# A change to a kernel

A Trainium2 kernel in Tile. Each change is traced through the code before it is run; then its result is given, and at the end why.

## The inputs

From the reference program:

~~~python
D_MODEL = 1024
BATCH = 1
SEQ = 256
DEPTH = 2
N_MIXERS = 2
SB_HEADS = 16
SB_HEAD_DIM = D_MODEL // SB_HEADS
Q_BLOCK = 128
RET_HEADS = 8
RET_QK_DIM = D_MODEL // RET_HEADS
RET_V_DIM = 2 * RET_QK_DIM
RET_CHUNK = 128
ROPE_BASE = 10000.0
N_EXPERTS = 16
N_GROUPS = 4
EXPERTS_PER_GROUP = N_EXPERTS // N_GROUPS
TOP_K = 2
D_EXPERT = D_MODEL // 2
N_SB = (DEPTH + 1) // 2
N_RET = DEPTH // 2
DEEPNORM_ALPHA = (2 * DEPTH) ** 0.25
DEEPNORM_BETA = (8 * DEPTH) ** -0.25
LN_EPS = 1e-5
kernel_name = "hybrid_stickbreak_retention_groupmoe"
_drawn_inputs = setup_inputs
def setup_inputs(seed: int = 0) -> dict:
    key = jax.random.key(seed)
    ks = jax.random.split(key, 20)
    D, F = D_MODEL, D_EXPERT
    nrm = jax.random.normal
    x = nrm(ks[0], (BATCH, SEQ, D), jnp.float32)
    c = nrm(ks[1], (BATCH, D), jnp.float32)
    positions = jnp.broadcast_to(jnp.arange(SEQ, dtype=jnp.int32)[None, :], (BATCH, SEQ))
    ada_w = nrm(ks[2], (DEPTH, 2, D, 3 * D), jnp.float32) * (0.5 * D ** -0.5)
    ada_b = nrm(ks[3], (DEPTH, 2, 3 * D), jnp.float32) * 0.02
    ln_g = 1.0 + 0.02 * nrm(ks[4], (DEPTH, 2, D), jnp.float32)
    ln_b = 0.02 * nrm(ks[5], (DEPTH, 2, D), jnp.float32)
    sb_col = jnp.concatenate([jnp.ones((2 * D,), jnp.float32), jnp.full((D,), DEEPNORM_BETA, jnp.float32)])
    sb_w_in = nrm(ks[6], (N_SB, D, 3 * D), jnp.float32) * (D ** -0.5) * sb_col
    sb_w_out = nrm(ks[7], (N_SB, D, D), jnp.float32) * (D ** -0.5) * DEEPNORM_BETA
    ret_col = jnp.concatenate([jnp.ones((2 * D,), jnp.float32), jnp.full((2 * D,), DEEPNORM_BETA, jnp.float32),
                               jnp.ones((2 * D,), jnp.float32)])
    ret_w_in = nrm(ks[8], (N_RET, D, 6 * D), jnp.float32) * (D ** -0.5) * ret_col
    ret_gn_g = 1.0 + 0.02 * nrm(ks[9], (N_RET, 2 * D), jnp.float32)
    ret_w_out = nrm(ks[10], (N_RET, 2 * D, D), jnp.float32) * ((2 * D) ** -0.5) * DEEPNORM_BETA
    router_w = nrm(ks[11], (D, N_EXPERTS), jnp.float32) * (D ** -0.5)
    router_b = nrm(ks[12], (N_EXPERTS,), jnp.float32) * 0.01
    moe_w_gate = nrm(ks[13], (DEPTH, N_EXPERTS, D, F), jnp.float32) * (D ** -0.5)
    moe_w_up = nrm(ks[14], (DEPTH, N_EXPERTS, D, F), jnp.float32) * (D ** -0.5) * DEEPNORM_BETA
    moe_w_down = nrm(ks[15], (DEPTH, N_EXPERTS, F, D), jnp.float32) * (F ** -0.5) * DEEPNORM_BETA
    return {"x": x, "c": c, "positions": positions, "ada_w": ada_w, "ada_b": ada_b,
            "ln_g": ln_g, "ln_b": ln_b, "sb_w_in": sb_w_in, "sb_w_out": sb_w_out,
            "ret_w_in": ret_w_in, "ret_gn_g": ret_gn_g, "ret_w_out": ret_w_out,
            "router_w": router_w, "router_b": router_b, "moe_w_gate": moe_w_gate,
            "moe_w_up": moe_w_up, "moe_w_down": moe_w_down}
def setup_inputs(seed=0):
    import zlib
    import numpy as np
    out = dict(_drawn_inputs(seed))
    spreads = {}
    factors = {'ret_gn_g': 20.059, 'router_b': 3.995}
    for name, (base, spread) in spreads.items():
        noise = np.random.default_rng([zlib.crc32(name.encode()), seed]).standard_normal(out[name].shape)
        drawn = base * np.exp(spread * noise) if base else spread * noise
        out[name] = __import__('jax').numpy.asarray(drawn.astype(out[name].dtype))
    for name, factor in factors.items():
        out[name] = (out[name] * factor).astype(out[name].dtype)
    return out
~~~

## The kernel

This version passes the check below.

~~~python
import math
from contextlib import ExitStack
import numpy as np
import concourse.bass as bass
import concourse.tile as tile
from concourse import mybir
from concourse._compat import with_exitstack
F32 = mybir.dt.float32
F32R = mybir.dt.float32r
BF16 = mybir.dt.bfloat16
I32 = mybir.dt.int32
AF = mybir.ActivationFunctionType
OP = mybir.AluOpType
AX = mybir.AxisListType
PSUM = bass.MemoryType.PSUM
TCARGS = {"schedule_with_timeline_sim": True}
P = 128
D = 1024
S = 256
NB = S // P
NK = D // P
DEPTH = 2
RH = 8
NE = 16
NG = 4
CAP = 64
ALPHA = (2 * DEPTH) ** 0.25
EPS = 1e-5
RQK = 128
BIG = 1e30
SLOTS = 9
STICK = {"wp": (4, 1024), "opu": (2, 512), "hB": (2, 2048), "E": (2, 512), "aux": (1, 640), "sb": (5, 768),
         "k4": (4, 1024), "qz": (2, 2048), "hA": (2, 2048), "wx": (1, 2048)}
RETEN = {"wp": (4, 1024), "opu": (2, 512), "hA": (2, 2048), "E": (2, 512), "og": (2, 1024), "hB": (2, 2048),
         "sg": (2, 1024), "v": (2, 1024), "rat": (4, 384), "rq": (1, 1024), "rk": (1, 1024), "ro1": (3, 512),
         "ro2": (2, 512)}
SPARSE = {"xn": (2, 1024), "xg": (3, 1024), "t2": (6, 512), "oneh": (2, 256), "pc": (1, 256), "pt": (2, 256),
          "wx": (9, 2048)}
BANKS = {"STICK": {"ps": 3, "po": 1, "pz": 1, "px": 1}, "RETEN": {"ps": 4, "po": 2, "pz": 1}, "SPARSE": {"ps": 8}}
def _const_arrays():
    i = np.arange(P)
    eye = np.eye(P, dtype=np.float32)
    negtri = np.where(i[:, None] >= i[None, :], -1.0, 0.0).astype(np.float32)
    strict = (i[:, None] < i[None, :]).astype(np.float32)
    incl = (i[:, None] <= i[None, :]).astype(np.float32)
    iota = np.broadcast_to(np.arange(1, CAP + 1, dtype=np.float32), (P, CAP))
    w4 = np.broadcast_to(np.arange(NG, 0, -1, dtype=np.float32), (P, NG))
    low = np.broadcast_to((np.arange(4)[None, :] < np.arange(4)[:, None]).astype(np.float32).reshape(1, 16), (P, 16))
    lg = np.log(1.0 - np.exp2(-5.0 - np.arange(RH, dtype=np.float64)))
    gp = np.exp(i[:, None] * lg)
    gm = np.exp(-i[:, None] * lg) * RQK ** -0.5
    gmx = np.exp((P - i[:, None]) * lg) * RQK ** -0.5
    invf = 1.0 / (np.float32(10000.0) ** (np.arange(0, RQK, 2, dtype=np.float32) / np.float32(RQK)))
    invf = np.broadcast_to(invf.astype(np.float32), (P, RQK // 2))
    hide = np.where(strict > 0, 0.0, -BIG).astype(np.float32)
    causal = np.concatenate([hide, np.zeros((P, P), np.float32), hide], 1)
    parts = {"eye": eye, "ones": np.ones((P, P)), "strict": strict, "incl": incl, "iota": iota, "low": low, "w4": w4,
             "gp": gp, "gp2": gp * gp, "gm": gm, "gmx": gmx, "invf": invf,
             "negtri": negtri, "mones": -np.ones((P, P)), "causal": causal}
    off, o = {}, 0
    for n, a in parts.items():
        off[n] = (o, o + a.shape[1])
        o += a.shape[1]
    return np.ascontiguousarray(np.concatenate([np.asarray(a, np.float32) for a in parts.values()], 1)), off
_CONST, _OFF = _const_arrays()
_KEPT = _OFF["negtri"][0]
@with_exitstack
def tile_trunk(ctx, tc, x, c, positions, ada_w, ada_b, ln_g, ln_b, sb_w_in, sb_w_out, ret_w_in, ret_gn_g,
               ret_w_out, router_w, router_b, moe_w_gate, moe_w_up, moe_w_down, const, out, mark=None):
    nc = tc.nc
    V, A, T, G, SY = nc.vector, nc.scalar, nc.tensor, nc.gpsimd, nc.sync
    mark = mark or (lambda s: None)
    cp = ctx.enter_context(tc.tile_pool(name="cp", bufs=1))
    wp = ctx.enter_context(tc.tile_pool(name="wp", bufs=SLOTS))
    mp = ctx.enter_context(tc.tile_pool(name="mp", bufs=2))
    state = {"n": 0}
    def nm(s):
        state["n"] += 1
        return f"{s}{state['n']}"
    def ps(shape=(P, 512), tag="ps"):
        return state["psum"].tile(list(shape), F32, tag=tag, name=nm(tag), bufs=state["banks"][tag])
    TAGS = {"hh": "hA", "hl": "hA", "oh": "hB", "ol": "hB", "wh": "wp", "wl": "wp", "kT": "k4", "v4": "k4",
            "hm": "opu", "rows": "sb", "cpad": "sb", "hT": "xg", "sphT": "xg", "hidT": "t2", "mosg": "t2", "moy": "t2", "moyh": "t2", "moyl": "t2",
            "dy": "t2", "spu": "t2"}
    def phase(name):
        leave()
        state["bufs"], state["banks"], state["name"] = globals()[name], BANKS[name], name
        state["open"] = [tc.tile_pool(name=nm("ph"), bufs=1, reuse_waits="tile"),
                         tc.tile_pool(name=nm("pp"), bufs=1, space=PSUM, reuse_waits="tile")]
        state["cur"], state["psum"] = [p.__enter__() for p in state["open"]]
        state["ring"] = ["w"] * SLOTS + ["wx"] * state["bufs"].get("wx", (0, 0))[0]
        state["at"] = 0
        for tag, (bufs, n) in state["bufs"].items():
            for _ in range(bufs):
                state["cur"].tile([P, n], F32, tag=tag, name=nm("lay"), bufs=bufs)
    def leave():
        for p in reversed(state.get("open", [])):
            p.__exit__(None, None, None)
        state["open"] = []
    def big(shape, name, dt=F32):
        tag = TAGS.get(name, name)
        return state["cur"].tile(list(shape), dt, tag=tag, name=nm(name), bufs=state["bufs"][tag][0])
    def tmp(shape, tag, bufs=2, dt=F32):
        return mp.tile(list(shape), dt, tag=tag, name=nm(tag), bufs=bufs)
    def keep(shape, name, dt=F32):
        return cp.tile(list(shape), dt, tag=name, name=name)
    def load(src):
        tag = state["ring"][state["at"] % len(state["ring"])]
        state["at"] += 1
        if tag == "wx":
            t = big([P, 4, 512], "wx")
        else:
            t = wp.tile([P, 4, 512], F32, tag="w", name=nm("w"))
        SY.dma_start(t, src.rearrange("(k p) f -> p k f", p=P))
        return t
    phase("STICK")
    xrows = x[0].rearrange("(b p) d -> p b d", p=P)
    outrows = out[0].rearrange("(b p) d -> p b d", p=P)
    con = keep([P, _KEPT], "con")
    SY.dma_start(con[:, 0:2 * P], const[:, 0:2 * P])
    C = {n: con[:, a:b] for n, (a, b) in _OFF.items() if b <= _KEPT}
    ident, ones = C["eye"], C["ones"]
    crow = tmp([8, P], "crow", 1)
    SY.dma_start(crow, c[0].rearrange("(k p) -> k p", p=P))
    rows = big([P, 2, P], "rows")
    SY.dma_start(rows[0:96, 0, :], ada_b.rearrange("l s (k p) -> (l s k) p", p=P))
    colp = ps()
    T.transpose(colp[:, 0:8], crow, ident[0:8, 0:8])
    cact = keep([P, NK], "cact")
    A.activation(cact, colp[:, 0:8], AF.Silu)
    cpad = big([P, NK, 32], "cpad")
    G.memset(cpad, 0.0)
    V.tensor_copy(cpad[:, :, 0:1], cact.unsqueeze(2))
    posi = keep([P, NB], "posi", I32)
    wr = keep([P, NK, NE], "wr")
    rb = keep([P, NE], "rb")
    counts = keep([P, 2, P], "counts", BF16)
    col = keep([P, 176], "col")
    def vectors():
        SY.dma_start(rows[0:32, 1, :], ln_g.rearrange("l s (k p) -> (l s k) p", p=P))
        SY.dma_start(rows[32:64, 1, :], ln_b.rearrange("l s (k p) -> (l s k) p", p=P))
        SY.dma_start(rows[64:80, 1, :], ret_gn_g[0].rearrange("(k p) -> k p", p=P))
        cq = ps()
        T.transpose(cq[:, 0:96], rows[0:96, 0, :], ident[0:96, 0:96])
        T.transpose(cq[:, 96:176], rows[0:80, 1, :], ident[0:80, 0:80])
        V.tensor_copy(col, cq[:, 0:176])
        SY.dma_start(con[:, 2 * P:_KEPT], const[:, 2 * P:_KEPT])
        SY.dma_start(posi, positions[0].rearrange("(b p) -> p b", p=P))
        SY.dma_start(wr, router_w.rearrange("(k p) e -> p k e", p=P))
        SY.dma_start(rb, router_b.rearrange("(o e) -> o e", o=1).to_broadcast([P, NE]))
        V.tensor_copy(counts[:, 0, :], C["strict"])
        V.tensor_copy(counts[:, 1, :], ones)
    def gcol(i):
        return col[:, 96 + 8 * i:104 + 8 * i]
    def bcol(i):
        return col[:, 128 + 8 * i:136 + 8 * i]
    def row_ps(cols):
        pt = ps()
        for q in range(4):
            T.matmul(pt[:, q * P:(q + 1) * P], cols[:, q:q + 1].to_broadcast([P, P]), ident,
                     start=(q == 0), stop=(q == 3))
        return pt
    trig = keep([P, 3, NB, 64], "trig")
    def rotary_tables():
        posf = tmp([P, NB], "posf", 1)
        V.tensor_copy(posf, posi)
        ang, nrev, r = [tmp([P, 64], f"ang{q}", 1) for q in range(3)]
        for b in range(NB):
            V.tensor_scalar(ang, C["invf"], posf[:, b:b + 1], None, op0=OP.mult)
            for w, sh in ((0, 0.25), (2, 0.0)):
                V.tensor_scalar(nrev, ang, 1.0 / (2.0 * math.pi), sh, op0=OP.mult, op1=OP.add)
                V.tensor_scalar(nrev, nrev, 12582912.0, None, op0=OP.add)
                V.tensor_scalar(nrev, nrev, -12582912.0, None, op0=OP.add)
                c1, c2 = 6.25, 17.0 / 512.0
                c3 = 2.0 * math.pi - c1 - c2
                V.scalar_tensor_tensor(r, nrev, -c1, ang, op0=OP.mult, op1=OP.add)
                V.scalar_tensor_tensor(r, nrev, -c2, r, op0=OP.mult, op1=OP.add)
                V.scalar_tensor_tensor(r, nrev, -c3, r, op0=OP.mult, op1=OP.add)
                if sh:
                    V.tensor_scalar(r, r, math.pi / 2.0, None, op0=OP.add)
                V.tensor_scalar(r, r, 3.1415925, -3.1415925, op0=OP.min, op1=OP.max)
                A.activation(trig[:, w, b, :], r, AF.Sin)
            V.tensor_scalar(trig[:, 1, b, :], trig[:, 2, b, :], -1.0, None, op0=OP.mult)
    sums = {}
    def ada_part(i, j, on_pe):
        l, s = divmod(i, 2)
        if i not in sums:
            sums[i] = tmp([P, 24], "sums", 3)
        e = big([P, 512], "E")
        o = ps() if on_pe else None
        for kt in range(2):
            wt = load(ada_w[l, s, kt * 512:(kt + 1) * 512, j * 512:(j + 1) * 512])
            for kk in range(4):
                k = 4 * kt + kk
                if on_pe:
                    T.matmul(o[32 * kk:32 * kk + 32, :], cpad[:, k, :], wt[:, kk, :], start=(kt == 0), stop=(kt == 1))
                elif k == 0:
                    V.tensor_scalar(e, wt[:, kk, :], cact[:, 0:1], None, op0=OP.mult)
                else:
                    V.scalar_tensor_tensor(e, wt[:, kk, :], cact[:, k:k + 1], e, op0=OP.mult, op1=OP.add)
        if on_pe:
            A.activation(e, o, AF.Copy)
        def rest():
            tp = ps([P, 4, P], "po" if state["name"] == "RETEN" else "ps")
            for q in range(4):
                T.matmul(tp[:, q, :], e[:, q * P:(q + 1) * P], ones, start=(q == 0), stop=(q == 3))
            V.tensor_tensor(sums[i][:, 4 * j:4 * j + 4], tp[:, :, 0],
                            col[:, 24 * i + 4 * j:24 * i + 4 * j + 4], op=OP.add)
            if j >= 2:
                V.tensor_scalar(sums[i][:, 4 * j:4 * j + 4], sums[i][:, 4 * j:4 * j + 4], 1.0, None, op0=OP.add)
        return rest
    def ada_mod(i):
        m2 = sums[i]
        if i == 0:
            return m2[:, 8:16], m2[:, 0:8]
        mod = tmp([P, 16], "mod", 2)
        V.tensor_tensor(mod[:, 8:16], gcol(i - 1), m2[:, 8:16], op=OP.mult)
        V.tensor_tensor(mod[:, 0:8], bcol(i - 1), m2[:, 8:16], op=OP.mult)
        V.tensor_tensor(mod[:, 0:8], mod[:, 0:8], m2[:, 0:8], op=OP.add)
        return mod[:, 8:16], mod[:, 0:8]
    def gate_row(i):
        gate = tmp([P, D], "gate", 1)
        for j in range(2):
            A.activation(gate[:, j * 512:(j + 1) * 512], row_ps(sums[i][:, 16 + 4 * j:20 + 4 * j]), AF.Copy)
        return gate
    todo, late = [], []
    def plan(i, js, on_pe=False):
        todo.extend((i, j, on_pe) for j in js)
    def fill(n=1):
        for _ in range(n):
            while late:
                late.pop(0)()
            if todo:
                late.append(ada_part(*todo.pop(0)))
    def urgent():
        return tc.high_priority(offset=1500)
    def flush():
        while todo or late:
            fill()
    def split_to(hi, lo, src):
        A.activation(hi, src, AF.Copy)
        return V.tensor_tensor(lo, src, hi, op=OP.subtract).ins
    def pieces(src):
        wt = load(src)
        for h in range(2):
            wh = big([P, 2, 512], "wh", F32R)
            wl = big([P, 2, 512], "wl", F32R)
            split_to(wh, wl, wt[:, 2 * h:2 * h + 2, :])
            for kk in range(2):
                yield 2 * h + kk, wh[:, kk, :], wl[:, kk, :]
    def mm3(dst, lh, ll, rh, rl, start, stop):
        T.matmul(dst, lh, rh, start=start, stop=False)
        T.matmul(dst, lh, rl, start=False, stop=False)
        state["mm"] = T.matmul(dst, ll, rh, start=False, stop=stop).ins
    def dense_tok(hh, hl, w, j, skew=False):
        out_ps = [ps() for _ in range(NB)]
        for kt in range(2):
            work = [(4 * kt + kk, wh, wl, b)
                    for kk, wh, wl in pieces(w[kt * 512:(kt + 1) * 512, j * 512:(j + 1) * 512]) for b in range(NB)]
            if skew and kt == 1:
                work.sort(key=lambda t: (t[3], t[0]))
            for k, wh, wl, b in work:
                mm3(out_ps[b], hh[:, k, b * P:(b + 1) * P], hl[:, k, b * P:(b + 1) * P], wh, wl,
                    k == 0, k == NK - 1)
        return out_ps
    def dense_feat(hh, hl, w, j):
        out_ps = [ps([P, 2, S]) for _ in range(2)]
        for kt in range(2):
            for kk, wh, wl in pieces(w[kt * 512:(kt + 1) * 512, j * 512:(j + 1) * 512]):
                k = 4 * kt + kk
                for m in range(4):
                    mm3(out_ps[m // 2][:, m % 2, :], wh[:, m * P:(m + 1) * P], wl[:, m * P:(m + 1) * P],
                        hh[:, k, :], hl[:, k, :], k == 0 and m % 2 == 0, k == NK - 1 and m % 2 == 1)
        return [out_ps[m // 2][:, m % 2, :] for m in range(4)]
    def transposed(src, k2):
        tp = ps([P, 2, S])
        for q in range(2):
            k = 2 * k2 + q
            for b in range(NB):
                T.transpose(tp[:, q, b * P:(b + 1) * P], src[b][:, k * P:(k + 1) * P], ident)
        return tp
    def shaped(dst, src, sc, sh, k):
        if k % 2:
            V.tensor_scalar(dst, src, sc[:, k:k + 1], sh[:, k:k + 1], op0=OP.mult, op1=OP.add)
        else:
            A.activation(dst, src, AF.Identity, scale=sc[:, k:k + 1], bias=sh[:, k:k + 1])
    def modulated(src, sc, sh):
        hh = big([P, NK, S], "hh", F32R)
        hl = big([P, NK, S], "hl", F32R)
        for k2 in range(NK // 2):
            tp = transposed(src, k2)
            h = big([P, 2, S], "hm")
            for q in range(2):
                shaped(h[:, q, :], tp[:, q, :], sc, sh, 2 * k2 + q)
            last = split_to(hh[:, 2 * k2:2 * k2 + 2, :], hl[:, 2 * k2:2 * k2 + 2, :], h)
        return hh, hl, last
    power = keep([P, 4], "power")
    G.memset(power, -0.5)
    def rstd_of(var, n):
        s = tmp([P, n], f"rs{n}")
        v = tmp([P, n], f"rv{n}")
        V.tensor_scalar(v, var, EPS, None, op0=OP.add)
        G.tensor_tensor(s, v, power[:, 0:n], op=OP.pow)
        u = tmp([P, n], f"ru{n}")
        V.tensor_tensor(u, s, s, op=OP.mult)
        V.tensor_tensor(u, u, v, op=OP.mult)
        V.tensor_scalar(u, u, -0.5, 1.5, op0=OP.mult, op1=OP.add)
        V.tensor_tensor(s, s, u, op=OP.mult)
        return s
    res = keep([P, NB, D], "res")
    def stats_tiles():
        return [tmp([P, 2, 6], f"st{b}", 1) for b in range(NB)]
    def accumulate(b, j, add, st):
        js = slice(j * 512, (j + 1) * 512)
        V.tensor_tensor(res[:, b, js], res[:, b, js], add, op=OP.add)
        if st:
            V.bn_stats(st[b][:, j, :], res[:, b, js])
    def moments(st, b):
        mv = tmp([P, 2], "mv")
        V.bn_aggr(mv, st[b])
        return mv[:, 0:1], rstd_of(mv[:, 1:2], 1)
    def norm(i, kind, st):
        mark(f"ln{i}")
        phase(kind)
        xn = []
        for b in range(NB):
            m, r = moments(st, b)
            t = big([P, D], "xn" if kind == "SPARSE" else "v")
            last = V.tensor_scalar(t, res[:, b, :], m, r, op0=OP.subtract, op1=OP.mult)
            xn.append(t)
        return xn, last.ins
    def affine(i, xn):
        for j in range(2):
            js = slice(j * 512, (j + 1) * 512)
            g, o = row_ps(gcol(i)[:, 4 * j:4 * j + 4]), row_ps(bcol(i)[:, 4 * j:4 * j + 4])
            for b in range(NB):
                V.scalar_tensor_tensor(res[:, b, js], xn[b][:, js], ALPHA, g, op0=OP.mult, op1=OP.mult)
                V.scalar_tensor_tensor(res[:, b, js], o, ALPHA, res[:, b, js], op0=OP.mult, op1=OP.add)
    def out_proj(oh, ol, w, gate, j, st):
        js = slice(j * 512, (j + 1) * 512)
        for b, pt in enumerate(dense_tok(oh, ol, w, j, skew=bool(st) and j == 1)):
            u = big([P, 512], "opu")
            V.tensor_tensor(u, pt, gate[:, js], op=OP.mult)
            accumulate(b, j, u, st)
    def stick_in(hh, hl, half, fill):
        w = sb_w_in[0]
        qz = big([P, 8, S], "qz")
        G.memset(qz, 0.0)
        kT = big([P, 4, S], "kT")
        v = big([P, NB, 512], "v4")
        for m, t in enumerate(dense_feat(hh, hl, w, half)):
            A.activation(qz[0:64, 2 * m, :], t[0:64, :], AF.Copy, scale=0.125)
            A.activation(qz[64:128, 2 * m + 1, :], t[64:128, :], AF.Copy, scale=0.125)
        fill()
        for m, t in enumerate(dense_feat(hh, hl, w, 2 + half)):
            V.tensor_copy(kT[:, m, :], t)
        fill()
        for b, t in enumerate(dense_tok(hh, hl, w, 4 + half)):
            V.tensor_copy(v[:, b, :], t)
        fill()
        return qz, kT, v
    def stick_attn(oh, ol, aux, qz, kT, v, half):
        negtri, mones, causal = aux[:, 0:P], aux[:, P:2 * P], aux[:, 2 * P:5 * P]
        if half == 0:
            tc.keep_in_program_order(A.preload_act_table_set("natural_log_exp_and_others"))
        for m in range(4):
            z = ps([P, 2, 512], "pz")
            for q in range(2):
                T.matmul(z[:, q, 0:256], kT[:, m, 0:P], qz[:, 2 * m + q, :], start=True, stop=False)
                T.matmul(z[:, q, 256:384], kT[:, m, P:S], qz[:, 2 * m + q, P:S], start=False, stop=True)
            a = big([P, 2, 384], "sb")
            V.tensor_tensor(a, z[:, :, 0:384], causal.unsqueeze(1).to_broadcast([P, 2, 384]), op=OP.add)
            e = big([P, 2, 384], "sb")
            A.activation(e, a, AF.Abs)
            A.activation(e, e, AF.Exp, scale=-1.0)
            A.activation(e, e, AF.Ln, bias=1.0)
            V.scalar_tensor_tensor(e, a, 0.0, e, op0=OP.max, op1=OP.add)
            sx = ps([P, 2, 512], "px")
            for q in range(2):
                T.matmul(sx[:, q, 0:384], negtri, e[:, q, :], start=True, stop=False)
                T.matmul(sx[:, q, P:2 * P], mones, e[:, q, 256:384], start=False, stop=True)
            V.tensor_tensor(a, a, sx[:, :, 0:384], op=OP.add)
            A.activation(a, a, AF.Exp)
            o = ps([P, S], "po")
            for q in range(2):
                hc = (2 * m + q) * 64
                T.matmul(o[64 * q:64 * q + 64, :], v[:, 0, hc:hc + 64], a[:, q, 0:256], start=True, stop=False)
                T.matmul(o[64 * q:64 * q + 64, P:S], v[:, 1, hc:hc + 64], a[:, q, 256:384], start=False, stop=True)
            k = 4 * half + m
            split_to(oh[:, k, :], ol[:, k, :], o)
    def rotated(pts):
        ts = []
        for b, pt in enumerate(pts):
            t1 = big([P, 8, 64], "ro1")
            t2 = big([P, 4, 2, 64], "ro2")
            V.tensor_tensor(t1, pt.rearrange("p (h d) -> p h d", d=64),
                            trig[:, 0, b, :].unsqueeze(1).to_broadcast([P, 8, 64]), op=OP.mult)
            p4 = pt.rearrange("p (h u d) -> p h u d", u=2, d=64)
            for u in range(2):
                V.tensor_tensor(t2[:, :, u, :], p4[:, :, 1 - u, :],
                                trig[:, 1 + u, b, :].unsqueeze(1).to_broadcast([P, 4, 64]), op=OP.mult)
            V.tensor_tensor(t1, t1, t2.rearrange("p h u d -> p (h u) d"), op=OP.add)
            ts.append(t1)
        return ts
    def ret_transposes(name, ts):
        dst = big([P, 4, S], name)
        for b, t in enumerate(ts):
            tp = ps([P, 4, P], "po")
            for h in range(4):
                T.transpose(tp[:, h, :], t.rearrange("p (h u) d -> p h (u d)", u=2)[:, h, :], ident)
            A.activation(dst[:, :, b * P:(b + 1) * P], tp, AF.Copy)
        return dst
    def ret_scores(qT, kT, at, half, hp):
        mask = C["incl"].unsqueeze(1).to_broadcast([P, 2, P])
        z2 = ps([P, 2, 512], "pz")
        for u in range(2):
            h = 2 * hp + u
            gh = 4 * half + h
            z = z2[:, u, :]
            T.matmul(z[:, 0:256], kT[:, h, 0:P], qT[:, h, :], start=True, stop=True)
            T.matmul(z[:, 256:384], kT[:, h, P:S], qT[:, h, P:S], start=True, stop=True)
            t = big([P, 384], "rat")
            zd = z.rearrange("p (u n) -> p u n", n=P)[:, 0:3:2, :]
            td = t.rearrange("p (u n) -> p u n", n=P)[:, 0:3:2, :]
            V.scalar_tensor_tensor(td, zd, C["gm"][:, gh:gh + 1], mask, op0=OP.mult, op1=OP.mult)
            A.activation(t[:, P:2 * P], z[:, P:2 * P], AF.Copy, scale=C["gmx"][:, gh:gh + 1])
            at.append(t)
    def ret_values(at, v, half, b):
        o = ps([P, 4, 256], "pz")
        st = tmp([P, 4, 6], "rst")
        mv = tmp([P, 4, 2], "rmv")
        for h in range(4):
            oh = o[:, h, :]
            vh = [v[h // 2][:, mb, (h % 2) * 256:(h % 2) * 256 + 256] for mb in range(NB)]
            if b == 0:
                T.matmul(oh, at[h][:, 0:P], vh[0], start=True, stop=True)
            else:
                T.matmul(oh, at[h][:, P:2 * P], vh[0], start=True, stop=False)
                T.matmul(oh, at[h][:, 2 * P:3 * P], vh[1], start=False, stop=True)
        for h in range(4):
            V.bn_stats(st[:, h, :], o[:, h, :])
        for h in range(4):
            V.bn_aggr(mv[:, h, :], st[:, h, :])
        vv = tmp([P, 4], "rvv")
        V.tensor_tensor(vv, mv[:, :, 1], C["gp2"][:, 4 * half:4 * half + 4], op=OP.mult)
        r = rstd_of(vv, 4)
        V.tensor_tensor(r, r, C["gp"][:, 4 * half:4 * half + 4], op=OP.mult)
        return o, mv, r
    def ret_gated(o, mv, r, sg, b):
        og = big([P, D], "og")
        for h in range(4):
            s = sg[h // 2][:, b, (h % 2) * 256:(h % 2) * 256 + 256]
            A.activation(s, s, AF.Copy, scale=r[:, h:h + 1])
            V.scalar_tensor_tensor(og[:, h * 256:(h + 1) * 256], o[:, h, :], mv[:, h, 0:1], s,
                                   op0=OP.subtract, op1=OP.mult)
        return og
    def ret_joined(og, half):
        oh = big([P, NK, S], "hh" if half else "oh", F32R)
        ol = big([P, NK, S], "hl" if half else "ol", F32R)
        for k2 in range(NK // 2):
            tp = ps([P, 2, S], "po")
            for q in range(2):
                k = 2 * k2 + q
                for b in range(NB):
                    T.transpose(tp[:, q, b * P:(b + 1) * P], og[b][:, k * P:(k + 1) * P], ident)
            for q in range(2):
                k = 2 * k2 + q
                g = col[:, 160 + 8 * half + k:161 + 8 * half + k]
                A.activation(oh[:, k, :], tp[:, q, :], AF.Copy, scale=g)
                V.scalar_tensor_tensor(ol[:, k, :], tp[:, q, :], g, oh[:, k, :], op0=OP.mult, op1=OP.subtract)
        return oh, ol
    def ret_out(oo, half, gate, j, st):
        out_proj(*oo, ret_w_out[0, half * D:(half + 1) * D, :], gate, j, st)
    def retention(xn, hh, hl, st, last, done):
        w = ret_w_in[0]
        oo, held = [], None
        for half in range(2):
            mark(f"ret{half}")
            with tc.issue_after(last):
                qs = rotated(dense_tok(hh, hl, w, half))
                if half == 0:
                    affine(1, xn)
                else:
                    og.append(ret_gated(*ret_values(at, v, 0, 1), sg, 1))
            with tc.issue_after(done):
                fill()
            ks = rotated(dense_tok(hh, hl, w, 2 + half))
            qT = ret_transposes("rq", qs)
            if half == 1:
                oo.append(ret_joined(og, 0))
            fill()
            v, sg, at, og = [], [], [], []
            for u in range(2):
                t = big([P, NB, 512], "v")
                for b, pt in enumerate(dense_tok(hh, hl, w, 4 + 2 * half + u)):
                    A.activation(t[:, b, :], pt, AF.Copy)
                v.append(t)
                if u == 0:
                    kT = ret_transposes("rk", ks)
                else:
                    ret_scores(qT, kT, at, half, 0)
                    ret_scores(qT, kT, at, half, 1)
                fill()
            for u in range(2):
                t = big([P, NB, 512], "sg")
                for b, pt in enumerate(dense_tok(hh, hl, w, 8 + 2 * half + u)):
                    A.activation(t[:, b, :], pt, AF.Silu)
                sg.append(t)
                if u == 0:
                    first = ret_values(at, v, half, 0)
                else:
                    og.append(ret_gated(*first, sg, 0))
                fill()
        mark("rout")
        gate = gate_row(2)
        with tc.issue_after(state["mm"]):
            og.append(ret_gated(*ret_values(at, v, 1, 1), sg, 1))
            ret_out(oo[0], 0, gate, 0, None)
            fill()
            ret_out(oo[0], 0, gate, 1, None)
            oo.append(ret_joined(og, 1))
            flush()
        for j in range(2):
            ret_out(oo[1], 1, gate, j, st)
    def small(shape, tag, dt=F32):
        return state["cur"].tile(list(shape), dt, tag=tag, name=nm(tag), bufs=1)
    def routing(lp):
        BG = NB * NG
        Lb = small([P, NB, NE], "L")
        V.tensor_tensor(Lb, lp[:, :, 0:NE], rb.unsqueeze(1).to_broadcast([P, NB, NE]), op=OP.add)
        L = Lb.rearrange("p b (g f) -> p (b g) f", f=4)
        Le = L.unsqueeze(3).to_broadcast([P, BG, 4, 4])
        Lj = L.unsqueeze(2).to_broadcast([P, BG, 4, 4])
        def flat(a):
            return a.rearrange("p b g -> p (b g)")
        def by4(a):
            return flat(a).unsqueeze(2).to_broadcast([P, BG, 4])
        def bc(a):
            return a.to_broadcast([P, NB, NG])
        gm = small([P, NB, NG], "gm")
        V.tensor_reduce(flat(gm), L, axis=AX.X, op=OP.max)
        ex = small([P, BG, 4], "ex")
        V.tensor_tensor(ex, L, by4(gm), op=OP.subtract)
        A.activation(ex, ex, AF.Exp)
        mx = small([P, NB, 1], "mx")
        V.tensor_reduce(mx, gm, axis=AX.X, op=OP.max)
        gd = small([P, NB, NG], "gd")
        V.tensor_tensor(gd, gm, bc(mx), op=OP.subtract)
        A.activation(gd, gd, AF.Exp)
        gt = small([P, BG, 4, 4], "rgt")
        V.tensor_tensor(gt, Lj, Le, op=OP.is_gt)
        eq = small([P, BG, 4, 4], "req")
        V.tensor_tensor(eq, Lj, Le, op=OP.is_equal)
        eqf = eq.rearrange("p g e j -> p g (e j)")
        V.tensor_tensor(eqf, eqf, C["low"].unsqueeze(1).to_broadcast([P, BG, 16]), op=OP.mult)
        V.tensor_tensor(gt, gt, eq, op=OP.add)
        top2 = small([P, BG, 4], "top2")
        V.tensor_reduce(top2, gt, axis=AX.X, op=OP.add)
        V.tensor_scalar(top2, top2, 2.0, None, op0=OP.is_lt)
        V.tensor_tensor(ex, ex, top2, op=OP.mult)
        sm = small([P, NB, NG], "sm")
        V.tensor_reduce(flat(sm), ex, axis=AX.X, op=OP.add)
        score = small([P, NB, NG], "score")
        V.tensor_tensor(score, gd, sm, op=OP.mult)
        top = small([P, NB, 1], "top")
        V.tensor_reduce(top, score, axis=AX.X, op=OP.max)
        fe = small([P, NB, NG], "fe")
        V.tensor_tensor(fe, score, bc(top), op=OP.is_equal)
        V.tensor_tensor(fe, fe, C["w4"].unsqueeze(1).to_broadcast([P, NB, NG]), op=OP.mult)
        V.tensor_reduce(top, fe, axis=AX.X, op=OP.max)
        selg = small([P, NB, NG], "selg")
        V.tensor_tensor(selg, fe, bc(top), op=OP.is_equal)
        sel = small([P, NB, NE], "sel", BF16)
        V.tensor_tensor(sel.rearrange("p b (g f) -> p (b g) f", f=4), top2, by4(selg), op=OP.mult)
        cnt = ps([P, NB, NE])
        T.matmul(cnt.rearrange("p b e -> p (b e)"), counts[:, 0, :], sel.rearrange("p b e -> p (b e)"),
                 start=True, stop=False)
        T.matmul(cnt[:, 1, :], counts[:, 1, :], sel[:, 0, :], start=False, stop=True)
        pos = small([P, NB, NE], "pos")
        V.scalar_tensor_tensor(pos, cnt, 1.0, sel, op0=OP.add, op1=OP.mult)
        def rest():
            V.reciprocal(sm, sm)
            V.tensor_tensor(ex, ex, by4(sm), op=OP.mult)
            comb = small([P, NB, NE], "comb")
            V.tensor_tensor(comb.rearrange("p b (g f) -> p (b g) f", f=4), ex, by4(selg), op=OP.mult)
            tot = ps([P, NE])
            for b in range(NB):
                T.matmul(tot, counts[:, 1, :], sel[:, b, :], start=(b == 0), stop=(b == NB - 1))
            most = small([P, 1], "most")
            V.tensor_reduce(most, tot, axis=AX.X, op=OP.max)
            flag = small([P, 1], "flag", I32)
            V.tensor_scalar(flag, most, float(CAP), None, op0=OP.is_gt)
            over = small([P, NB, NE], "over")
            V.scalar_tensor_tensor(over, pos, float(CAP), comb, op0=OP.is_gt, op1=OP.mult)
            return comb, over, flag
        return pos, rest
    def spill(l, xn, sc, sh, over, flag, gate):
        fv = nc.values_load(flag[0:1, 0:1], skip_runtime_bounds_check_because="only compared with zero")
        with tc.If(fv > 0):
            for b in range(NB):
                hT = big([P, NK, P], "sphT")
                for k2 in range(NK // 2):
                    tp = ps([P, 2, P])
                    for q in range(2):
                        k = 2 * k2 + q
                        T.transpose(tp[:, q, :], xn[b][:, k * P:(k + 1) * P], ident)
                        shaped(hT[:, k, :], tp[:, q, :], sc, sh, k)
                with tc.For_i(0, NE, 1) as e:
                    def dyn(w, r0, c0):
                        t = big([P, 1, 512], "dy")
                        G.dma_start(t, w[l, bass.ds(e, 1), r0:r0 + P, c0:c0 + 512].rearrange(
                            "e (k p) f -> p (e k) f", p=P))
                        return t
                    def up(w):
                        o = ps()
                        for k in range(NK):
                            t = dyn(w, P * k, 0)
                            T.matmul(o, hT[:, k, :], t[:, 0, :], start=(k == 0), stop=(k == NK - 1))
                        return o
                    pg = up(moe_w_gate)
                    pu = up(moe_w_up)
                    s = big([P, 512], "mosg")
                    A.activation(s, pg, AF.Silu)
                    V.tensor_tensor(s, s, pu, op=OP.mult)
                    tp = ps([P, 4, P])
                    for f in range(4):
                        T.transpose(tp[:, f, :], s[:, f * P:(f + 1) * P], ident)
                    hidT = big([P, 4, P], "hidT")
                    V.tensor_copy(hidT, tp)
                    for j in range(2):
                        po = ps()
                        for f in range(4):
                            t = dyn(moe_w_down, P * f, j * 512)
                            T.matmul(po, hidT[:, f, :], t[:, 0, :], start=(f == 0), stop=(f == 3))
                        u = big([P, 512], "spu")
                        V.scalar_tensor_tensor(u, po, over[:, b, 0:1], gate[:, j * 512:(j + 1) * 512],
                                               op0=OP.mult, op1=OP.mult)
                        accumulate(b, j, u, None)
                    nxt = small([P, NE], "nxt")
                    V.tensor_copy(nxt[:, 0:NE - 1], over[:, b, 1:NE])
                    V.tensor_copy(nxt[:, NE - 1:NE], over[:, b, 0:1])
                    V.tensor_copy(over[:, b, :], nxt)
    def moe(l, i, xn, sc, sh, st, after):
        with urgent():
            hT = [big([P, 4, S], "hT") for _ in range(2)]
            lp = ps([P, NB, P])
            for k2 in range(NK // 2):
                tp = transposed(xn, k2)
                for q in range(2):
                    k = 2 * k2 + q
                    shaped(hT[k // 4][:, k % 4, :], tp[:, q, :], sc, sh, k)
                    for b in range(NB):
                        T.matmul(lp[:, b, :].rearrange("p (r e) -> p r e", e=NE),
                                 hT[k // 4][:, k % 4, b * P:(b + 1) * P],
                                 wr[:, k, :].unsqueeze(1).to_broadcast([P, P // NE, NE]),
                                 start=(k == 0 and b == 0), stop=(k == NK - 1 and b == NB - 1))
            pos, rest = routing(lp)
        def gather(p, between):
            oneh = big([P, NB, 2, CAP], "oneh")
            V.tensor_tensor(oneh, pos[:, :, 2 * p:2 * p + 2].unsqueeze(3).to_broadcast([P, NB, 2, CAP]),
                            C["iota"].unsqueeze(1).unsqueeze(1).to_broadcast([P, NB, 2, CAP]), op=OP.is_equal)
            xg = big([P, NK, P], "xg")
            for kt in range(2):
                gp = ps([P, 4, P])
                for kk in range(4):
                    k = 4 * kt + kk
                    for b in range(NB):
                        T.matmul(gp[:, kk, :], xn[b][:, k * P:(k + 1) * P], oneh[:, b].rearrange("p e s -> p (e s)"),
                                 start=(kk == 0 and b == 0), stop=(kk == 3 and b == NB - 1))
                for kk in range(4):
                    shaped(xg[:, 4 * kt + kk, :], gp[:, kk, :], sc, sh, 4 * kt + kk)
                if kt == 0:
                    between()
            return oneh, xg
        def spread(p, oneh):
            pc = big([P, NB, 2, CAP], "pc")
            V.tensor_tensor(pc, oneh, comb[:, :, 2 * p:2 * p + 2].unsqueeze(3).to_broadcast([P, NB, 2, CAP]),
                            op=OP.mult)
            tpc = ps([P, NB, P])
            for b in range(NB):
                T.transpose(tpc[:, b, :], pc[:, b].rearrange("p e s -> p (e s)"), ident)
            cs = tmp([P, 1], "cs")
            V.tensor_reduce(cs, tpc, axis=AX.XY, op=OP.add)
            pt = big([P, NB, P], "pt", F32R)
            V.tensor_scalar(pt, tpc, 0.0, None, op0=OP.is_gt)
            return pt, cs
        mark(f"m{i}g")
        with urgent():
            nxt = gather(0, lambda: None)
        comb, over, flag = rest()
        held = []
        for p in range(NE // 2):
            mark(f"m{i}p{p}")
            oneh, xg = nxt
            last = p == NE // 2 - 1
            def up(w):
                o = ps()
                for kt in range(2):
                    ts = [load(w[l, 2 * p + u, 512 * kt:512 * kt + 512, :]) for u in range(2)]
                    for kk in range(4):
                        k = 4 * kt + kk
                        for u in range(2):
                            T.matmul(o[64 * u:64 * u + 64, :], xg[:, k, u * CAP:(u + 1) * CAP],
                                     ts[u][:, kk, :], start=(k == 0), stop=(k == NK - 1))
                return o
            pg = up(moe_w_gate)
            while held:
                held.pop(0)()
            sgt = big([P, 512], "mosg")
            A.activation(sgt, pg, AF.Silu)
            if p == 0:
                gate = gate_row(i)
            pu = up(moe_w_up)
            if p == 0:
                affine(i - 1, xn)
            V.tensor_tensor(sgt, sgt, pu, op=OP.mult)
            pt, cs = spread(p, oneh)
            hidT = big([P, 4, P], "hidT")
            def turn():
                tph = ps([P, 4, P])
                for f in range(4):
                    T.transpose(tph[:, f, :], sgt[:, f * P:(f + 1) * P], ident)
                V.tensor_copy(hidT, tph)
            if last:
                turn()
            else:
                nxt = gather(p + 1, turn)
            for j in range(2):
                py = ps()
                ts = [load(moe_w_down[l, 2 * p + u, :, j * 512:(j + 1) * 512]) for u in range(2)]
                for f in range(4):
                    for u in range(2):
                        T.matmul(py[64 * u:64 * u + 64, :], hidT[:, f, u * CAP:(u + 1) * CAP], ts[u][:, f, :],
                                 start=(f == 0), stop=(f == 3))
                y = big([P, 512], "moy")
                V.scalar_tensor_tensor(y, py, cs, gate[:, j * 512:(j + 1) * 512], op0=OP.mult, op1=OP.mult)
                yh = big([P, 512], "moyh", F32R)
                yl = big([P, 512], "moyl", F32R)
                split_to(yh, yl, y)
                def scatter(j=j, yh=yh, yl=yl, pt=pt, s=st if last else None):
                    for b in range(NB):
                        so = ps()
                        T.matmul(so, pt[:, b, :], yh, start=True, stop=False)
                        T.matmul(so, pt[:, b, :], yl, start=False, stop=True)
                        accumulate(b, j, so, s)
                held.append(scatter)
                if j == 1:
                    held.pop(0)()
            if last or p == 1:
                while held:
                    held.pop(0)()
            if p == 1:
                spill(l, xn, sc, sh, over, flag, gate)
            after(p)
    mark("ada0")
    plan(0, range(4), on_pe=True)
    fill()
    vectors()
    fill(2)
    SY.dma_start(res, xrows)
    aux = big([P, 5 * P], "aux")
    fill()
    SY.dma_start(aux, const[:, _KEPT:])
    flush()
    sc, sh = ada_mod(0)
    mark("mod0")
    hh, hl, _ = modulated([res[:, b, :] for b in range(NB)], sc, sh)
    A.activation(res, res, AF.Copy, scale=ALPHA)
    plan(0, range(4, 6))
    plan(1, range(6))
    plan(2, range(4))
    oh = big([P, NK, S], "oh", F32R)
    ol = big([P, NK, S], "ol", F32R)
    for half in range(2):
        mark(f"sin{half}")
        qkv = stick_in(hh, hl, half, fill)
        mark(f"sat{half}")
        stick_attn(oh, ol, aux, *qkv, half)
    mark("sout")
    fill(2)
    gate = gate_row(0)
    st = stats_tiles()
    for j in range(2):
        out_proj(oh, ol, sb_w_out[0], gate, j, st)
        fill()
    flush()
    with urgent():
        xn, last = norm(0, "SPARSE", st)
        sc, sh = ada_mod(1)
    mark("moe1")
    st = stats_tiles()
    moe(0, 1, xn, sc, sh, st, lambda p: rotary_tables() if p == 4 else None)
    with urgent():
        xn, last = norm(1, "RETEN", st)
        sc, sh = ada_mod(2)
        mark("mod2")
        hh, hl, done = modulated(xn, sc, sh)
    plan(2, range(4, 6))
    plan(3, range(6))
    st = stats_tiles()
    retention(xn, hh, hl, st, last, done)
    with urgent():
        xn, last = norm(2, "SPARSE", st)
        sc, sh = ada_mod(3)
    mark("moe3")
    st = stats_tiles()
    moe(1, 3, xn, sc, sh, st, lambda p: None)
    mark("ln3")
    rows_ = []
    for cols in (gcol(3), bcol(3)):
        t = big([P, D], "xn")
        for j in range(2):
            A.activation(t[:, j * 512:(j + 1) * 512], row_ps(cols[:, 4 * j:4 * j + 4]), AF.Copy)
        rows_.append(t)
    for b in range(NB):
        m, r = moments(st, b)
        for j in range(2):
            js = slice(j * 512, (j + 1) * 512)
            y = res[:, b, js]
            V.scalar_tensor_tensor(y, y, m, rows_[0][:, js], op0=OP.subtract, op1=OP.mult)
            V.scalar_tensor_tensor(y, y, r, rows_[1][:, js], op0=OP.mult, op1=OP.add)
            SY.dma_start(outrows[:, b, js], y)
    leave()
_INS = ['x', 'c', 'positions', 'ada_w', 'ada_b', 'ln_g', 'ln_b', 'sb_w_in', 'sb_w_out', 'ret_w_in', 'ret_gn_g',
        'ret_w_out', 'router_w', 'router_b', 'moe_w_gate', 'moe_w_up', 'moe_w_down']
def kernel(**inputs):
    import concourse.bacc as bacc
    from concourse.bass_utils import run_bass_kernel_spmd
    nc = bacc.Bacc("TRN2", target_bir_lowering=False, num_devices=1)
    arrays, args = {}, []
    for name in _INS:
        arrays[f"in_{name}"] = np.ascontiguousarray(inputs[name])
    arrays["in_const"] = _CONST
    for name, a in arrays.items():
        args.append(nc.dram_tensor(name, a.shape, mybir.dt.from_np(a.dtype), kind="ExternalInput").ap())
    o = nc.dram_tensor("out_0_dram", (1, S, D), F32, kind="ExternalOutput").ap()
    with tile.TileContext(nc, **TCARGS) as tc:
        tile_trunk(tc, *args, o)
    r = run_bass_kernel_spmd(nc, [arrays], core_ids=[0])
    return r.results[0]["out_0_dram"]
~~~

## The check

Each version is built for the chip and then run in the instruction-level simulator with its race detector on. The run must end, and the outputs must be finite and agree with the reference within bounds. A version can fail by a data race, a semaphore race, a deadlock, NaN or inf, wrong values, a read of memory that it has not written, or a refusal by the build. The simulator fills memory that was never written with NaN and refuses most reads of bytes that still belong to an earlier tile. Tile gives a tile its slot at its first write; tiles of one tag take their slots in the order in which the code first writes them, while other ready work may be reordered; a deadlock over slots is found when the kernel is built.

## Change 1, to the kernel above

~~~diff
--- before.py
+++ after.py
@@ -34,8 +34,8 @@
 RETEN = {"wp": (4, 1024), "opu": (2, 512), "hA": (2, 2048), "E": (2, 512), "og": (2, 1024), "hB": (2, 2048),
          "sg": (2, 1024), "v": (2, 1024), "rat": (4, 384), "rq": (1, 1024), "rk": (1, 1024), "ro1": (3, 512),
          "ro2": (2, 512)}
-SPARSE = {"xn": (2, 1024), "xg": (3, 1024), "t2": (6, 512), "oneh": (2, 256), "pc": (1, 256), "pt": (2, 256),
-          "wx": (9, 2048)}
+SPARSE = {"xn": (2, 1024), "xg": (2, 1024), "t2": (6, 512), "oneh": (2, 256), "pc": (1, 256), "pt": (2, 256),
+          "wx": (10, 2048)}
 BANKS = {"STICK": {"ps": 3, "po": 1, "pz": 1, "px": 1}, "RETEN": {"ps": 4, "po": 2, "pz": 1}, "SPARSE": {"ps": 8}}
 def _const_arrays():
     i = np.arange(P)
@@ -80,8 +80,8 @@
     def ps(shape=(P, 512), tag="ps"):
         return state["psum"].tile(list(shape), F32, tag=tag, name=nm(tag), bufs=state["banks"][tag])
     TAGS = {"hh": "hA", "hl": "hA", "oh": "hB", "ol": "hB", "wh": "wp", "wl": "wp", "kT": "k4", "v4": "k4",
-            "hm": "opu", "rows": "sb", "cpad": "sb", "hT": "xg", "sphT": "xg", "hidT": "t2", "mosg": "t2", "moy": "t2", "moyh": "t2", "moyl": "t2",
-            "dy": "t2", "spu": "t2"}
+            "hm": "opu", "rows": "sb", "cpad": "sb", "hT": "t2", "sphT": "xg", "hidT": "t2", "mosg": "t2", "moy": "t2", "moyh": "t2", "moyl": "t2",
+            "dy": "t2", "rank": "pc", "spu": "t2"}
     def phase(name):
         leave()
         state["bufs"], state["banks"], state["name"] = globals()[name], BANKS[name], name
@@ -547,9 +547,9 @@
         gd = small([P, NB, NG], "gd")
         V.tensor_tensor(gd, gm, bc(mx), op=OP.subtract)
         A.activation(gd, gd, AF.Exp)
-        gt = small([P, BG, 4, 4], "rgt")
+        pair = big([P, 2, BG, 4, 4], "rank")
+        gt, eq = pair[:, 0], pair[:, 1]
         V.tensor_tensor(gt, Lj, Le, op=OP.is_gt)
-        eq = small([P, BG, 4, 4], "req")
         V.tensor_tensor(eq, Lj, Le, op=OP.is_equal)
         eqf = eq.rearrange("p g e j -> p g (e j)")
         V.tensor_tensor(eqf, eqf, C["low"].unsqueeze(1).to_broadcast([P, BG, 16]), op=OP.mult)
@@ -642,16 +642,16 @@
                     V.tensor_copy(over[:, b, :], nxt)
     def moe(l, i, xn, sc, sh, st, after):
         with urgent():
-            hT = [big([P, 4, S], "hT") for _ in range(2)]
             lp = ps([P, NB, P])
             for k2 in range(NK // 2):
                 tp = transposed(xn, k2)
+                hT = big([P, 2, S], "hT")
                 for q in range(2):
                     k = 2 * k2 + q
-                    shaped(hT[k // 4][:, k % 4, :], tp[:, q, :], sc, sh, k)
+                    shaped(hT[:, q, :], tp[:, q, :], sc, sh, k)
                     for b in range(NB):
                         T.matmul(lp[:, b, :].rearrange("p (r e) -> p r e", e=NE),
-                                 hT[k // 4][:, k % 4, b * P:(b + 1) * P],
+                                 hT[:, q, b * P:(b + 1) * P],
                                  wr[:, k, :].unsqueeze(1).to_broadcast([P, P // NE, NE]),
                                  start=(k == 0 and b == 0), stop=(k == NK - 1 and b == NB - 1))
             pos, rest = routing(lp)
~~~

### Trace

1. The diff, hunk by hunk.
 - `SPARSE`: `xg` goes from 3 to 2 slots of 1024 words; `wx` goes from 9 to 10 slots of 2048 words. The ring in `phase` grows from 18 to 19 entries.
 - `TAGS`: `hT` moves from tag `xg` to tag `t2` (6 slots of 512 words); a new name `rank` maps to tag `pc` (1 slot of 256 words).
 - `routing`: `gt` and `eq`, formerly `small` tiles `rgt` and `req` of [P, 8, 4, 4], become halves of one `pair` [P, 2, 8, 4, 4] in `pc`.
 - `moe`: two `hT` tiles [P, 4, S] become four tiles [P, 2, S], each made inside the `k2` loop; indices change from `hT[k // 4][:, k % 4]` to `hT[:, q]`.

2. Space. Per partition, before: xn 2·4096 = 8192, xg 3·4096 = 12288, t2 6·2048 = 12288, oneh 2·1024 = 2048, pc 1024, pt 2·1024 = 2048, wx 9·8192 = 73728; sum 111616 bytes. After: xg 8192, wx 81920; sum 115712. Growth is 4096. The `small` tiles `rgt` and `req` leave: each is 8·4·4·4 = 512 bytes, so 1024 go. Net growth is about 3072 bytes.

3. Does the total still fit? The outer pools, by bytes:
 - `cp`: con holds eye 128, ones 128, strict 128, incl 128, iota 64, low 16, w4 4, gp 8, gp2 8, gm 8, gmx 8, invf 64 = 692 words, 2768 bytes. cact 32, posi 8, wr 512, rb 64, counts 2·128·2 = 512, col 704, trig 3·2·64·4 = 1536, power 16, res 8192. Sum 14344.
 - `wp`: 9·8192 = 73728.
 - `mp`: crow 512; posf 8; ang0-2 3·256 = 768; sums 3·96 = 288; mod 2·64 = 128; gate 4096; rs1, rv1, ru1 2·4 each = 24; rs4, rv4, ru4 2·16 each = 96; st0, st1 2·48 = 96; mv 16; rst 2·96 = 192; rmv 2·32 = 64; rvv 32; cs 8. Sum 6328.
 Outer sum 94400. The SPARSE small tiles: L 128, gm 32, ex 128, mx 8, gd 32, top2 128, sm 32, score 32, top 8, fe 32, selg 32, sel 64, pos 128, comb 128, most 4, flag 4, over 128, nxt 64 = 1112 after the change. SPARSE total 115712 + 1112 = 116824. Grand total 94400 + 116824 = 211224 bytes.

4. The limit: the Trainium skill's SBUF page gives 224 KiB active less 16 KiB of DMA scratch, about 208 KiB, or about 212,800 bytes. Headroom is about 1,600 bytes before padding. The padding rule speaks of 32×128B; if each tile rounds to 32 bytes per partition, the little tiles grow: in `cp` con 2768 to 2784 (+16), posi +24, power +16; in `mp` posf +24, the six rs/rv/ru1 buffers +28 each = 168, rs/rv/ru4 6·16 = 96, st0/st1 48 to 64 = +32, mv 2·24 = 48, rvv 2·16 = 32, cs 2·28 = 56; in small mx +24, top +24, most +28, flag +28. Sum 16+24+16+24+168+96+32+48+32+56+104 = 616. That gives 211840, about 1,000 under the limit.

5. Does RETEN bound the total instead? wp 16384, opu 4096, hA 16384, E 4096, og 8192, hB 16384, sg 8192, v 8192, rat 6144, rq 4096, rk 4096, ro1 6144, ro2 4096 = 102496 or so, below SPARSE. The old SPARSE total was 214296−... correction: old total is 211224 − 3072 = 208152, so the old kernel left 4840 bytes and the new one about 1,600. The change spends that slack; it fits by the printed lines.

6. `rank` in `pc`: 2·8·16 = 256 words, exactly the slot's 256. `pair[:, 0]` has shape [P, 8, 4, 4], as `Lj` and `Le`; `eq.rearrange("p g e j -> p g (e j)")` merges contiguous dims. Who writes before the first read? `is_gt` writes all of half 0 and `is_equal` all of half 1; then the multiply, the add and `tensor_reduce` read them. The two operands of `V.tensor_tensor(gt, gt, eq, ...)` start at the same partition, all F32 on VectorE. Legal.

7. Does the single `pc` slot get asked for too early? `pair` is last read at `V.tensor_reduce(top2, gt, ...)`. The first `pc` tile is in `spread(0, oneh)`, whose `comb` input follows from routing and which is later in code. Its first write waits for the release of `pair`; that release depends on no later tile. No cycle.

8. `hT` in `t2`: 2·256 = 512 words, exactly the slot. First writes: four tiles, k2 = 0..3, into six slots; next t2 writers are `mosg` (fifth) and `hidT` (sixth) of pair 0, then `moy`, which reuses slot 0. Tile k2 = 0 is last read by the matmuls for k = 0, 1, b = 0, 1, which need only `wr` and `lp`. Those finish without any t2 tile. The shaped writes cover [P, q, 256] for q = 0 and 1 before any matmul of that q. Closed.

9. Accumulation in `lp` is one group in one bank: start only at k=0, b=0, and stop at k=7, b=1; the order of the loop is the same as before. `lp[:, b, :]` for b = 1 is written with bits clear after the first start and so overwrites, as the PSUM page of the Trainium skill states. PSUM use is unchanged. `lp` now precedes no new PSUM tile.

10. Is two `xg` slots enough? Order of xg first writes: gather(0), gather(1), ... and `sphT`. Gather(p+1) at pair p: the new xg takes the slot of xg(p−1), whose last readers are `up(moe_w_up)` matmuls of pair p−1, issued before. xg(p) stays live only until pair p's up matmuls, which precede gather(p+1) in code. No cycle.

11. The spill at p = 1: xg(2) was already gathered by `nxt = gather(p + 1, turn)` and is live across the `If`. Slots: xg(0) slot 0, xg(1) slot 1, xg(2) slot 0. `sphT` for b = 0 takes slot 1, after xg(1)'s last reader, pair 1's up matmuls, done before the If. `sphT` for b = 1 would be the fifth tile: slot order gives slot 0, which still holds xg(2), read only in pair 2, after the If. Does the allocator demand strict rotation? Page text says slots come from a free pool, so b = 1 may take slot 1, freed once the b = 0 `For_i` ends. Under three slots before, xg(2) was live likewise: a strict rotation would give hT slots 0,1; xg(0) 2, xg(1) 0, xg(2) 1, sphT 2, 0: no conflict there, so the passing code does not settle it.

12. Then the free pool decides: the scheduler "allocate[s] slots from free pool". With xg(2) holding one slot, `sphT` b = 0 takes the other, is released after its last matmul in the loop, and `sphT` b = 1 follows. Other evidence of the pool discipline: t2 at p = 1 in the spill. Before the If, the held scatters are drained, so t2 has hidT, mosg, moy pieces all dead; t2 demand in the loop (dy, mosg, hidT, spu) is unaltered.

13. The ring: 9 `w` and 10 `wx`, `state["at"]` modulo 19. At pair p, `up` holds 4 loads, down 2+2; each load's readers are matmuls right after. The ten `wx` slots match `state["bufs"]["wx"]`, since the ring is formed from it. No line counts on 18.

14. Weighing. No new uncovered read, no race, arithmetic unchanged. The riskiest points are the tight SBUF total (about 1 KiB spare) and the two `sphT` tiles beside live xg(2); the free-pool allocation closes the second, the byte sum the first. The forecast is a pass, with doubt on these two points.

Verdict before the run: it passes the check (chance of passing: 73 in 100).

### Result

The version deadlocked.

~~~text
DeadlockException: Deadlock detected!
Tile wx566_2610 (needed by I-2611, InstDMACopy from kernel.py::114) is waiting for a slot of tag 'wx' of pool 'ph268' (bufs=10); all of that tag's slots are held by wx507_2366, wx508_2368, wx509_2378, wx510_2380, wx522_2437, wx523_2439, wx528_2456, wx529_2458, wx536_2483, wx537_2485.
Tile pc548_2543 (needed by I-2544, InstTensorTensor from kernel.py::677) is waiting for a slot of tag 'pc' of pool 'ph268' (bufs=1); all of that tag's slots are held by pc511_2391.
Tile oneh590_2705 (needed by I-2706, InstTensorTensor from kernel.py::660) is waiting for a slot of tag 'oneh' of pool 'ph268' (bufs=2); all of that tag's slots are held by oneh516_2401, oneh553_2553.
Tile w547_2532 (needed by I-2533, InstDMACopy from kernel.py::114) is waiting for a slot of tag 'w' of pool 'wp' (bufs=9); all of that tag's slots are held by w501_2339, w502_2341, w503_2351, w504_2353, w538_2495, w539_2497, w544_2518, w545_2520, w546_2530.
Tile sphT422_2080 (needed by I-2079, BassTileConditionalBlock from kernel.py::599) is waiting for a slot of tag 'xg' of pool 'ph268' (bufs=2); only 1 of that tag's slots is held (by xg402_1985), but this control-flow block can't start until as many are free as its body uses.
If the tiles on a line above must be live at the same time, raise bufs= for their tag or give some of them another tag.
  line 837, in kernel: with tile.TileContext(nc, **TCARGS) as tc:
~~~

## Why change 1 failed

Another version passed the same check. Against the failing version:

~~~diff
--- before.py
+++ after.py
@@ -597,8 +597,8 @@
     def spill(l, xn, sc, sh, over, flag, gate):
         fv = nc.values_load(flag[0:1, 0:1], skip_runtime_bounds_check_because="only compared with zero")
         with tc.If(fv > 0):
+            hT = big([P, NK, P], "sphT")
             for b in range(NB):
-                hT = big([P, NK, P], "sphT")
                 for k2 in range(NK // 2):
                     tp = ps([P, 2, P])
                     for q in range(2):
~~~

The change cuts `xg` from 3 slots to 2, but `spill` still draws two tiles from that tag: `for b in range(NB)` unrolls and each trip makes a `big([P, NK, P], "sphT")`. At pair 1, `nxt = gather(p + 1, turn)` runs before `spill`, so pair 2's `xg` is live across `with tc.If(fv > 0)`. Counting `nm` names forward from xg402 through that gather, the two down projections and four `so` tiles reaches 422, the number of sphT422, so xg402 is pair 2's tile.

The message states the deciding rule: the block "can't start until as many are free as its body uses". It needs two, and only one is free. xg402 is freed only by pair 2's `up` matmuls. Their `o = ps()` comes after the block's own `ps` tiles, and one tag is first written in code order, so those matmuls likely wait on the block. The message does not name `ps`. The `w`, `wx`, `pc` and `oneh` lines are later work queued behind this.

Moving `hT = big([P, NK, P], "sphT")` above the `b` loop makes the body use one slot, which is a cure. In the passing kernel, three slots less one held left the two needed.

On a chip. The build stops while the instructions are being ordered, so no program exists and nothing reaches a chip.

The trace in hindsight. Steps 11 and 12 found the right pair, two `sphT` tiles beside a live xg(2), and closed it wrongly: "`sphT` b = 0 takes the other, is released after its last matmul in the loop, and `sphT` b = 1 follows". That assumed a release and a new allotment inside the `If`, unchecked. Step 12 drew it from the phrase about the free pool, though an `If` is scheduled as one discrete unit; counting 3 − 1 = 2 before the change and 2 − 1 = 1 after it against two `sphT` tiles showed the shortage. Step 11 also said the passing code "does not settle it" after testing only rotation; its third slot was the protection. Step 10's "No cycle" left the block out.

Step 5's RETEN sum is 106496, not 102496, and its "214296" is a slip that it corrects itself; neither matters, as SPARSE remains larger. Step 5 also leaves out STICK, whose 116224 bytes exceed the old SPARSE's 113752, so before padding the old kernel left about 2,200 bytes, not 4840; after the change SPARSE, at 116824, is the larger, so the forecast of a fit stands.

To carry over. When a change lowers a tag's slot count, count the tiles of that tag made inside each `tc.If` body, unrolled Python trips included, as slots that the body uses, up to the number the tag has (the `t2` tiles of this body far outnumber their six slots in the version that passed), and add the tiles of that tag that are live across the block.
